# A change to a kernel

A Trainium2 kernel in Tile. Each change is traced through the code before it is run; then its result is given, and at the end why.

## The inputs

From the reference program:

~~~python
D_MODEL = 1024
BATCH = 1
SEQ = 256
DEPTH = 1
MEM_LEN = 256
D_CONV = D_MODEL
CONV_KERNEL = 31
D_SHORT = D_MODEL
SHORT_KERNEL = 3
D_POOL = D_MODEL
POOL_WINDOWS = (2, 4, 8, 16)
N_POOL_GROUPS = 4
POOL_GROUP = D_POOL // N_POOL_GROUPS
N_BRANCHES = 3
D_IN_PROJ = 2 * D_CONV + 3 * D_SHORT + D_POOL + N_BRANCHES * D_MODEL
N_XHEADS = 4
XHEAD_DIM = D_MODEL // N_XHEADS
N_EXPERTS = 32
TOP_K = 4
D_EXPERT = D_MODEL
SWIGLU_LIMIT = 7.0
SWIGLU_ALPHA = 1.702
EXPERT_BLOCK = 128
DEEPNORM_ALPHA = float((2 * DEPTH) ** 0.25)
DEEPNORM_BETA = float((8 * DEPTH) ** -0.25)
LN_EPS = 1e-5
kernel_name = "hybrid_conv_pool_xattn_moe_deepnorm"
~~~

The reference program's inputs, by name, type and shape:

~~~text
x: float32 [1, 256, 1024]
mem: float32 [1, 256, 1024]
mem_ln_g: float32 [1024]
mem_ln_b: float32 [1024]
w_in: float32 [1, 1024, 9216]
b_in: float32 [1, 9216]
conv_a_w: float32 [1, 31, 1024]
conv_a_b: float32 [1, 1024]
ln_a_g: float32 [1, 1024]
ln_a_b: float32 [1, 1024]
w_a_out: float32 [1, 1024, 1024]
b_a_out: float32 [1, 1024]
conv_b_w: float32 [1, 3, 1024]
w_b_out: float32 [1, 1024, 1024]
pool_w: float32 [1, 4, 256, 256]
pool_scale: float32 [1, 1024]
w_mix_out: float32 [1, 1024, 1024]
ln1_g: float32 [1, 1024]
ln1_b: float32 [1, 1024]
w_xq: float32 [1, 1024, 1024]
w_xk: float32 [1, 1024, 1024]
w_xv: float32 [1, 1024, 1024]
w_xo: float32 [1, 1024, 1024]
ln2_g: float32 [1, 1024]
ln2_b: float32 [1, 1024]
router_w: float32 [1, 1024, 32]
router_b: float32 [1, 32]
w_gu: float32 [1, 32, 1024, 2048]
b_gu: float32 [1, 32, 2048]
w_down: float32 [1, 32, 1024, 1024]
b_down: float32 [1, 32, 1024]
ln3_g: float32 [1, 1024]
ln3_b: float32 [1, 1024]
~~~

## The kernel

This version passes the check below. Parts that the changes do not touch are left out, as marked.

~~~python
from contextlib import ExitStack
from collections import deque
import numpy as np
import concourse.bass as bass
import concourse.tile as tile
from concourse import mybir
from concourse.bass import ds
from concourse._compat import with_exitstack
FP = mybir.dt.float32
FR = mybir.dt.float32r
BF = mybir.dt.bfloat16
I32 = mybir.dt.int32
AF = mybir.ActivationFunctionType
OP = mybir.AluOpType
AX = mybir.AxisListType.X
PSUM = bass.MemoryType.PSUM
D = 1024
T = 256
NE = 32
TAPS = 31
CAP = 64
ALPHA = float(2.0 ** 0.25)
EPS = 1e-5
LIMIT = 7.0
SWISH = 1.702
WINS = (2, 4, 8, 16)
PC = {}
_n = 0
for _name, _w in (("b_in", 72), ("conv_a", 8 * TAPS), ("conv_a_b", 8), ("ln_a_g", 8), ("ln_a_b", 8),
                  ("b_a_out", 8), ("conv_b", 24), ("pool_scale", 8), ("inv", 64), ("mem_g", 8), ("mem_b", 8),
                  ("ln2_g", 8), ("ln2_b", 8), ("router", 256), ("router_b", 32), ("b_gu", 512)):
    PC[_name] = _n
    _n += _w
NPAR = _n
NPAR1 = PC["router"]
NATIVE_IN = ()
POOL_AFTER = (3, 6)
def dense_order():
# ... lines 39 to 42 left out
    for i in range(8):
        o += [("in", 24 + i), ("in", 32 + i), ("in", 16 + i)]
        if i in POOL_AFTER:
            o.append(("pool", POOL_AFTER.index(i)))
    o += [("xv", (kp, 0)) for kp in range(4)]
    for i in range(8):
        o += [("b_out", i), ("in", 56 + i), ("in", 64 + i)]
    o += [("in", 48 + i) for i in range(8)]
    o += [("xk", i) for i in range(8)]
    o += [("a_out", i) for i in range(8)]
    o += [("mix", (kp, h)) for h in range(2) for kp in range(4)]
    o += [("xv", (kp, 1)) for kp in range(4)]
    o += [("xq", i) for i in range(8)]
    o += [("xo", (0, 0)), ("xo", (0, 1)), ("xo", (1, 0)), ("xo", (1, 1)),
          ("xo", (2, 0)), ("xo", (3, 0)), ("xo", (2, 1)), ("xo", (3, 1))]
    return o
ORDER = dense_order()
NU = len(ORDER)
NATIVE = {u for u, (k, a) in enumerate(ORDER) if k in ("xk", "xv") or (k == "in" and a in NATIVE_IN)}
RA, RE, RB = 5, 4, 12
UW = 2048
NR = RA + RE + RB
NW = NE * 12
RING_AT = tuple(range(28, 28 + 4 * 2 * RA, 4)) + tuple(range(106, 106 + 3 * 2 * RE, 3))
SLACK = 4
AHEAD = 4
ASLACK = 0
EARLY_BG = True
MEM_AT = 8
class Paced:
    def __init__(self, engine, clock, key):
        self._e, self._c, self._k = engine, clock, key
    def __getattr__(self, name):
        f = getattr(self._e, name)
        def call(*args, **kw):
            o = kw.get("out", args[0] if args else None)
            n = 1
            for x in o.shape[1:]:
                n *= x
            if self._k == "pe":
                rate = n / 2400.0
                if name == "transpose":
                    t = rate * 2
                else:
                    t = rate if args[1].dtype == FR else 4 * rate
            elif self._k == "act":
                t = 0.2 + n / 1400.0
            else:
                src = kw.get("in_", args[1] if len(args) > 1 else None)
                if name in ("bn_stats", "tensor_reduce"):
                    n = 1
                    for x in src.shape[1:]:
                        n *= x
                fast = name in ("tensor_scalar", "tensor_copy")
                t = 0.13 + n * (0.00052 if fast else 0.00104)
            self._c[self._k] += t
            return f(*args, **kw)
        return call
@with_exitstack
def trunk(ctx, tc, xT, xn, mem, wd, wm, bdn, par, rows, out, upto=None):
    nc = tc.nc
    clock = {"pe": 6.0, "dve": 4.0, "act": 4.0, "step": 0, "hold": 0}
    POOL, SP = nc.gpsimd, nc.sync
    PE, DVE, ACT = (Paced(e, clock, k) for e, k in ((nc.tensor, "pe"), (nc.vector, "dve"), (nc.scalar, "act")))
    ctx.enter_context(tc.manual_schedule())
    perm = ctx.enter_context(tc.tile_pool(name="perm", bufs=1))
    ringA = ctx.enter_context(tc.tile_pool(name="ringA", bufs=1))
    dense = ExitStack()
    early = ExitStack()
    ep = early.enter_context(tc.tile_pool(name="early", bufs=1, side="right"))
    bp = dense.enter_context(tc.tile_pool(name="big", bufs=1))
    big = {k: None for k in range(9)}
    dp = dense.enter_context(tc.tile_pool(name="dense", bufs=1))
    pp = dense.enter_context(tc.tile_pool(name="dpsum", bufs=1, space=PSUM))
    def slot(k, shape, dt, name):
        return bp.tile(shape, dt, name=name, tag=f"b{k}")
    raw, whi, wlo = {}, {}, {}
    LOOK = 2
    def load(u):
        raw[u] = dp.tile([128, D], FP, name="raw", tag="raw", bufs=3)
        SP.dma_start(out=raw[u], in_=wd[u])
    x_lo = slot(0, [128, 8, T], FR, "x_lo")
    aconv = slot(1, [128, 8, T], FP, "aconv")
    bu_hi = slot(2, [128, 8, T], FR, "bu_hi")
    K = slot(3, [128, 8, T], FP, "K")
    pool1 = slot(4, [128, 2, 4, T], FR, "pool1")
    x_hi = slot(5, [128, 8, T], FR, "x_hi")
    bu_lo = slot(6, [128, 8, T], FR, "bu_lo")
    pool0 = slot(7, [128, 2, 4, T], FR, "pool0")
    pooled = [pool0, pool1]
    memT = slot(8, [128, 8, T], FP, "memT")
    x_raw = ep.tile([128, 8, T], FP, name="x_raw", tag="x_raw")
    cprod = ep.tile([128, 8, T], FP, name="cprod")
# ... lines 136 to 141 left out
    pt = perm.tile([128, NPAR], FP, name="par")
    SP.dma_start(out=pt[:, :NPAR1], in_=par[:, :NPAR1])
    load(2)
    memn = ep.tile([128, 2, D], FP, name="memn", tag="e1")
    def mem_load():
        SP.dma_start(out=memn, in_=mem.rearrange("(c p) d -> p c d", p=128))
    def pc(name, j, n=1):
        return pt[:, PC[name] + j:PC[name] + j + n]
    jp = dp.tile([128, 128], I32, name="jp", tag="z5")
    POOL.iota(jp, pattern=[[1, 128]], base=0, channel_multiplier=-1)
    ident = perm.tile([128, 128], FP, name="ident")
    DVE.tensor_scalar(ident, jp, 0.0, None, op0=OP.is_equal)
    ones = perm.tile([128, 128], FP, name="ones")
    DVE.memset(ones, 1.0 / D)
    dummy = perm.tile([128, 1], FP, name="dummy")
    eps = perm.tile([128, 1], FP, name="eps")
    DVE.memset(eps, EPS)
    onesb = perm.tile([128, 128], BF, name="onesb")
    DVE.memset(onesb, 1.0)
    below = perm.tile([128, 128], BF, name="below")
    DVE.tensor_scalar(below, jp, 0.0, None, op0=OP.is_gt)
    slots = perm.tile([128, CAP], FP, name="slots")
    POOL.iota(slots, pattern=[[1, CAP]], base=1, channel_multiplier=0, allow_small_or_imprecise_dtypes=True)
    def split(hi, lo, src):
        ACT.activation(hi, src, AF.Copy)
        DVE.tensor_tensor(lo, src, hi, op=OP.subtract)
    pend = []
    def split_late(hi, lo, src):
        pend.append(lambda: split(hi, lo, src))
    def run_pend():
        while pend:
            pend.pop(0)()
    def split_raw(u):
        if u in NATIVE:
            return
        whi[u] = dp.tile([128, D], FR, name="whi", tag="whi", bufs=3)
        wlo[u] = dp.tile([128, D], FR, name="wlo", tag="wlo", bufs=3)
        split(whi[u], wlo[u], raw[u])
    def tmp(name, dt=FP, w=T):
        return dp.tile([128, w], dt, name=name, tag="t1", bufs=6)
    def pd(name="pd"):
        return pp.tile([128, 512], FP, name=name, tag="pd", bufs=5)
    def ptile(name="pt"):
        return pp.tile([128, 512], FP, name=name, tag="pt", bufs=3)
    def mm_ch(u, hi, lo, rw):
        p = pd()[:, :T]
        if u in NATIVE:
            w = raw[u].rearrange("p (k c) -> p k c", k=8)
            for k in range(8):
                PE.matmul(p, w[:, k, :], rw[:, k, :], start=(k == 0), stop=(k == 7))
        else:
            h = whi[u].rearrange("p (k c) -> p k c", k=8)
            l = wlo[u].rearrange("p (k c) -> p k c", k=8)
            for k in range(8):
                PE.matmul(p, h[:, k, :], hi[:, k, :], start=(k == 0), stop=False)
                PE.matmul(p, h[:, k, :], lo[:, k, :], start=False, stop=False)
                PE.matmul(p, l[:, k, :], hi[:, k, :], start=False, stop=(k == 7))
        return p
    def mm_tok(u, acc, hi, lo, rw, kp, first, last):
        for c in range(2):
            for k in range(2):
# ... lines 203 to 206 left out
                if u in NATIVE:
                    PE.matmul(acc[c], rw[:, kk, ts], raw[u][:, ws], start=s, stop=e)
                else:
                    PE.matmul(acc[c], hi[:, kk, ts], whi[u][:, ws], start=s, stop=False)
                    PE.matmul(acc[c], hi[:, kk, ts], wlo[u][:, ws], start=False, stop=False)
                    PE.matmul(acc[c], lo[:, kk, ts], whi[u][:, ws], start=False, stop=e)
    bg = deque()
    later = {}
    def run_bg(limit):
        while urgent and clock["dve"] < limit:
            urgent.popleft()()
        while clock["dve"] < limit and conv_step():
            pass
        while bg and clock["dve"] < limit and clock["step"] >= clock["hold"]:
            fn, hold = bg.popleft()
            fn()
            if hold:
                clock["hold"] = clock["step"] + hold
    def flush_bg():
        while conv_step():
            pass
        while bg:
            bg.popleft()[0]()
    def bgadd(fn, hold=0):
        bg.append((fn, hold))
    def at(key, fn):
        later.setdefault(key, []).append(fn)
    def ln_rows(pool, j, **kw):
        r = pool.tile([128, 2, D], FP, name=f"rows{j}", **kw)
        for a in range(2):
            POOL.dma_start(out=r[:, a, :], in_=rows[2 * j + a:2 * j + a + 1, :].to_broadcast([128, D]))
        return r
    def ln_tiles(n):
        st = perm.tile([128, 2, 2, 6], FP, name=f"st{n}", tag="ln_st")
        mv = perm.tile([128, 2, 2], FP, name=f"mv{n}", tag="ln_mv")
        rs = perm.tile([128, 3, 2], FP, name=f"rs{n}", tag="ln_rs")
        return st, mv, rs
    def ln_part(t, c, h, st):
        DVE.bn_stats(out=st[:, c, h, :], in_=t[:, c, h * 512:(h + 1) * 512])
    def ln_scale(c, st, mv, rs, shift):
        c0, c1 = (c, c + 1) if c is not None else (0, 2)
        for k in range(c0, c1):
            DVE.bn_aggr(out=mv[:, k, :], in_=st[:, k])
        ACT.activation(rs[:, 0, c0:c1], mv[:, c0:c1, 1], AF.Sqrt, bias=eps)
        DVE.reciprocal(rs[:, 1, c0:c1], rs[:, 0, c0:c1])
        if shift:
            DVE.scalar_tensor_tensor(rs[:, 2, c0:c1], mv[:, c0:c1, 0], -1.0, rs[:, 1, c0:c1],
                                     op0=OP.mult, op1=OP.mult)
    def ln_apply(o, t, c, mv, rs, g, b):
        DVE.scalar_tensor_tensor(t[:, c, :], t[:, c, :], mv[:, c, 0:1], g, op0=OP.subtract, op1=OP.mult)
        DVE.scalar_tensor_tensor(o[:, c, :], t[:, c, :], rs[:, 1, c:c + 1], b, op0=OP.mult, op1=OP.add)
    def ln_unit(o, t, c, mv, rs, act):
        if act:
            ACT.activation(o[:, c, :], t[:, c, :], AF.Identity, scale=rs[:, 1, c:c + 1], bias=rs[:, 2, c:c + 1])
        else:
            DVE.tensor_scalar(o[:, c, :], t[:, c, :], mv[:, c, 0:1], rs[:, 1, c:c + 1],
                              op0=OP.subtract, op1=OP.mult)
    def transposed(src, evac):
        for j in range(4):
            p = ptile("tr").rearrange("p (d t) -> p d t", d=2)
            for c in range(2):
                for d in range(2):
                    k = 2 * j + d
                    PE.transpose(p[:, d, c * 128:(c + 1) * 128], src[:, c, k * 128:(k + 1) * 128], ident)
            evac(j, p)
    def mem_norm():
        st, mv, rs = ln_tiles(0)
        for c in range(2):
            for h in range(2):
                ln_part(memn, c, h, st)
        ln_scale(None, st, mv, rs, True)
        for c in range(2):
            ln_unit(memn, memn, c, mv, rs, True)
    def mem_transpose():
        def ev(j, p):
            for d in range(2):
                k = 2 * j + d
                ACT.activation(memT[:, k, :], p[:, d, :], AF.Identity, scale=pc("mem_g", k), bias=pc("mem_b", k))
        transposed(memn, ev)
    upad = [ep.tile([128, TAPS - 1 + T], FP, name=f"u{i}") for i in range(8)]
    for i in range(8):
        POOL.memset(upad[i][:, :TAPS - 1], 0.0)
    prods = {"n": 0}
    def conv_first(i):
        for j in (i, i + 1):
            ACT.activation(aconv[:, j, :], upad[j][:, 0:T], AF.Identity, bias=pc("conv_a_b", j),
                           scale=pc("conv_a", j * TAPS))
    def conv_prod(i, k):
        n = prods["n"]
        prods["n"] += 1
        if n == 0:
            prods["buf"] = [cprod, ep.tile([128, 8, T], FP, name="cprod", tag="x_raw")]
        n %= 8
        t = prods["buf"][n // 4][:, 2 * (n % 4):2 * (n % 4) + 2, :]
        for j in range(2):
            ACT.activation(t[:, j, :], upad[i + j][:, k:k + T], AF.Identity, scale=pc("conv_a", (i + j) * TAPS + k))
        prods[i, k] = t
    def conv_tap(i, k):
        if (i, k) in prods:
            a = aconv[:, i:i + 2, :]
            DVE.tensor_tensor(a, a, prods.pop((i, k)), op=OP.add)
            return
        for j in (i, i + 1):
            a = aconv[:, j, :]
            DVE.scalar_tensor_tensor(a, upad[j][:, k:k + T], pc("conv_a", j * TAPS + k), a, op0=OP.mult, op1=OP.add)
    ready, active, plan = deque(), deque(), deque()
    def conv_pair(i):
        ready.append((i, deque(range(TAPS))))
    def conv_plan():
        while len(active) < 2 and ready:
            active.append(ready.popleft())
        if active:
# ... lines 319 to 327 left out
    def conv_step():
        while len(plan) <= AHEAD and (active or ready):
            conv_plan()
        if not plan:
            return False
        i, k = plan.popleft()
        if k:
            conv_tap(i, k)
        if k == TAPS - 1:
            conv_sum(i)
        return True
    an_hi = an_lo = None
    csum = {}
    def conv_sum(i):
        if i == 0:
            csum["s"] = perm.tile([128, T], FP, name="csum", tag="lgT")
            DVE.tensor_tensor(csum["s"], aconv[:, 0], aconv[:, 1], op=OP.add)
        else:
            for j in range(2):
                DVE.tensor_tensor(csum["s"], csum["s"], aconv[:, i + j], op=OP.add)
    def ln_a():
# ... lines 349 to 353 left out
        def red(src):
            box["p"] = ptile("mean")[:, :T]
            PE.matmul(box["p"], ones, src(), start=True, stop=True)
        def center():
            for h in range(2):
                s = slice(4 * h, 4 * h + 4)
                DVE.tensor_tensor(aconv[:, s], aconv[:, s], box["p"][:, None, :].to_broadcast([128, 4, T]),
                                  op=OP.subtract)
                ACT.activation(sq[:, s], aconv[:, s], AF.Square)
        def tree():
            DVE.tensor_tensor(sq[:, 0:2], sq[:, 0:2], sq[:, 2:4], op=OP.add)
            DVE.tensor_tensor(sq[:, 4:6], sq[:, 4:6], sq[:, 6:8], op=OP.add)
            DVE.tensor_tensor(sq[:, 0:2], sq[:, 0:2], sq[:, 4:6], op=OP.add)
            DVE.tensor_tensor(sq[:, 0], sq[:, 0], sq[:, 1], op=OP.add)
        def fin():
            std = tmp("std")
            ACT.activation(std, box["p"], AF.Sqrt, bias=eps)
            DVE.reciprocal(std, std)
            box["r"] = std
        def quarter(h):
            s = slice(2 * h, 2 * h + 2)
            DVE.tensor_tensor(aconv[:, s], aconv[:, s], box["r"][:, None, :].to_broadcast([128, 2, T]), op=OP.mult)
            for i in range(2 * h, 2 * h + 2):
                ACT.activation(sq[:, i, :], aconv[:, i, :], AF.Sigmoid, bias=pc("ln_a_b", i), scale=pc("ln_a_g", i))
                DVE.tensor_scalar(aconv[:, i, :], aconv[:, i, :], pc("ln_a_g", i), pc("ln_a_b", i),
                                  op0=OP.mult, op1=OP.add)
        def finish(h):
            s = slice(2 * h, 2 * h + 2)
            DVE.tensor_tensor(aconv[:, s], aconv[:, s], sq[:, s], op=OP.mult)
            split(an_hi[:, s], an_lo[:, s], aconv[:, s])
        bgadd(lambda: red(lambda: csum["s"]))
        bgadd(center)
        bgadd(tree, 1)
        bgadd(lambda: red(lambda: sq[:, 0]))
        bgadd(fin)
        bgadd(lambda: quarter(0))
        for h in range(1, 4):
            bgadd(lambda h=h: quarter(h))
            bgadd(lambda h=h: finish(h - 1))
        bgadd(lambda: finish(3))
    PADW = 16
    wpad = [dp.tile([128, 2, PADW + T], FP, name=f"wp{i}", tag=f"z{i}") for i in (0, 1, 2, 5)]
# ... lines 396 to 399 left out
    def flush_urgent():
        while urgent:
            urgent.popleft()()
    def pool_in(c, p):
        g, j = divmod(c, 2)
        cur = wpad[3 * (g % 2)]
        ACT.activation(cur[:, j, PADW:], p, AF.Identity, bias=pc("b_in", 40 + c))
        if j == 0:
            return
# ... lines 409 to 411 left out
        def grow(k, n):
            src, dst = box["src"], wpad[1 + n % 2]
            DVE.tensor_tensor(dst[:, :, PADW:], src[:, :, PADW:], src[:, :, PADW - k:PADW - k + T], op=OP.add)
            box["src"] = dst
        def fin():
            src = box["src"]
            pf = box["pf"] = dp.tile([128, 2, T], FP, name="pf", tag="z4")
            DVE.scalar_tensor_tensor(pf, src[:, :, PADW:], 1.0 / win, cur[:, :, PADW:], op0=OP.mult, op1=OP.subtract)
            inv = pc("inv", g * 16, win)
            DVE.tensor_tensor(pf[:, :, :win], src[:, :, PADW:PADW + win],
                              inv[:, None, :].to_broadcast([128, 2, win]), op=OP.mult)
            DVE.tensor_tensor(pf[:, :, :win], pf[:, :, :win], cur[:, :, PADW:PADW + win], op=OP.subtract)
        def out():
            l = (g % 2) * 2
            split(pooled[g // 2][:, 0, l:l + 2], pooled[g // 2][:, 1, l:l + 2], box["pf"])
        k, n = 1, 0
        while k < win:
            urgent.append(lambda k=k, n=n: grow(k, n))
            k, n = 2 * k, n + 1
        urgent.append(fin)
        urgent.append(out)
    def mm_pool(u, h):
# ... lines 434 to 436 left out
        for j in range(4):
            p = pd()[:, :T]
            for k in range(2):
                s = (j // 2) * 2 + k
                PE.matmul(p, wh[:, j, k], pooled[h][:, 0, s], start=(k == 0), stop=False)
                PE.matmul(p, wh[:, j, k], pooled[h][:, 1, s], start=False, stop=False)
                PE.matmul(p, wl[:, j, k], pooled[h][:, 0, s], start=False, stop=(k == 1))
            c = 4 * h + j
            ACT.activation(m[:, c, :], p, AF.Identity, scale=pc("pool_scale", c))
    cpt = dp.tile([128, 2, 2 + T], FP, name="cp", tag="z3")
    POOL.memset(cpt[:, :, :2], 0.0)
    hold = {}
    def ev_gate_c(i, p):
        t = tmp("gc")
        ACT.activation(t, p, AF.Identity, bias=pc("b_in", 24 + i))
        hold["gc"] = t
    def ev_v(i, p):
        cv = cpt[:, i % 2, :]
        DVE.scalar_tensor_tensor(cv[:, 2:], p, pc("b_in", 32 + i), hold["gc"], op0=OP.add, op1=OP.mult)
        t = tmp("c3")
        w = lambda k: pc("conv_b", i * 3 + k)
        ACT.activation(t, cv[:, 0:T], AF.Identity, scale=w(0))
        DVE.scalar_tensor_tensor(t, cv[:, 1:1 + T], w(1), t, op0=OP.mult, op1=OP.add)
        DVE.scalar_tensor_tensor(t, cv[:, 2:2 + T], w(2), t, op0=OP.mult, op1=OP.add)
        hold["c3"] = t
    def ev_gate_b(i, p):
        t = tmp("bu")
        DVE.scalar_tensor_tensor(t, p, pc("b_in", 16 + i), hold["c3"], op0=OP.add, op1=OP.mult)
        split_late(bu_hi[:, i, :], bu_lo[:, i, :], t)
    state = {}
    def ev_q(i, p):
        h, j = divmod(i, 2)
        if j == 0:
            state["q", h] = dp.tile([128, 2, T], FP, name="q", tag=f"z{h % 2}")
        ACT.activation(state["q", h][:, j, :], p, AF.Copy, scale=1.0 / 16.0)
    def scores(h):
        q = state["q", h]
        sp = ptile("sc").rearrange("p (c m) -> p c m", c=2)
        for c in range(2):
            for kd in range(2):
                PE.matmul(sp[:, c, :], q[:, kd, c * 128:(c + 1) * 128], K[:, 2 * h + kd, :],
                          start=(kd == 0), stop=(kd == 1))
        mx = dp.tile([128, 4], FP, name="mx", tag="mx", bufs=2)
        DVE.tensor_reduce(out=mx[:, 0:2], in_=sp, axis=AX, op=OP.max, negate=True)
        pr = dp.tile([128, 2, T], FP, name="pr", tag=f"z{2 + h % 2}")
        for c in range(2):
            ACT.activation(pr[:, c, :], sp[:, c, :], AF.Exp, bias=mx[:, c:c + 1], accum_out=mx[:, 2 + c:3 + c])
        DVE.reciprocal(mx[:, 2:4], mx[:, 2:4])
        for c in range(2):
            DVE.tensor_scalar(pr[:, c, :], pr[:, c, :], mx[:, 2 + c:3 + c], None, op0=OP.mult)
        state["pr", h] = pr
    def prob_t(h):
        p = ptile("prT").rearrange("p (m t) -> p m t", m=2)
        for mc in range(2):
            for c in range(2):
                PE.transpose(p[:, mc, c * 128:(c + 1) * 128], state["pr", h][:, c, mc * 128:(mc + 1) * 128], ident)
        t = dp.tile([128, 2, T], FP, name="prTs", tag=f"z{4 + h % 2}")
        ACT.activation(t, p, AF.Copy)
        state["prT", h] = t
    def pv(h):
        t = state["prT", h]
        p = ptile("pv").rearrange("p (d t) -> p d t", d=2)
        for d in range(2):
            c0 = h * 256 + d * 128
            for mc in range(2):
                PE.matmul(p[:, d, :], state["V"][:, mc, c0:c0 + 128], t[:, mc, :], start=(mc == 0), stop=(mc == 1))
        split(state["o_hi"][:, 2 * h:2 * h + 2, :], state["o_lo"][:, 2 * h:2 * h + 2, :], p)
# ... lines 504 to 506 left out
    def router_fold():
        wb = tmp("wb").rearrange("p (k e) -> p k e", k=8)
        sh3 = [128, 8, NE]
        sw = tmp("sw")[:, :2 * NE].rearrange("p (a e) -> p a e", a=2)
        DVE.tensor_tensor(wb, rw, pc("ln2_b", 0, 8)[:, :, None].to_broadcast(sh3), op=OP.mult)
        DVE.tensor_tensor(rw, rw, pc("ln2_g", 0, 8)[:, :, None].to_broadcast(sh3), op=OP.mult)
        for a, src in enumerate((rw, wb)):
            DVE.tensor_reduce(out=sw[:, a, :], in_=src.rearrange("p k e -> p e k"), axis=AX, op=OP.add)
        state["sw"] = sw
    def router_sums():
        p = ptile("sw")[:, :2 * NE].rearrange("p (a e) -> p a e", a=2)
        PE.matmul(p, ones, state["sw"], start=True, stop=True)
        DVE.tensor_scalar(swg[:, 0, :], p[:, 0, :], float(D), None, op0=OP.mult)
        DVE.scalar_tensor_tensor(swg[:, 1, :], p[:, 1, :], float(D), pc("router_b", 0, NE), op0=OP.mult, op1=OP.add)
    def router_half(h):
        x1 = state["x1"]
        if h == 0:
            state["lp"] = ptile("lgT")
        rT = {}
        for j in (2 * h, 2 * h + 1):
            p = pd("tr").rearrange("p (d t) -> p d t", d=2)
            for d in range(2):
                for c in range(2):
                    k = 2 * j + d
                    PE.transpose(p[:, d, c * 128:(c + 1) * 128], x1[:, c, k * 128:(k + 1) * 128], ident)
            rT[j] = dp.tile([128, 2, T], FP, name="rT", tag=f"z{j}")
            ACT.activation(rT[j][:, 0], p[:, 0], AF.Copy)
            if h == 1:
                ln_part(x1, j - 2, 1, state["ln"][0])
            DVE.tensor_copy(out=rT[j][:, 1], in_=p[:, 1])
        for k in range(4 * h, 4 * h + 4):
            PE.matmul(state["lp"][:NE, :T], rw[:, k, :], rT[k // 2][:, k % 2], start=(k == 0), stop=(k == 7))
    def residual(base, acc, h, c):
        s = slice(h * 512, (h + 1) * 512)
        DVE.scalar_tensor_tensor(base[:, c, s], base[:, c, s], ALPHA, acc[c], op0=OP.mult, op1=OP.add)
    ring = {}
    pools = {"ra": ringA}
    def ring_place(n):
        k = n % NR
        p, k = ("ra", k) if k < RA else ("re", k - RA) if k < RA + RE else ("rb", k - RA - RE)
        return pools[p], f"{p}{k}"
    def ring_load(n, pool, tag, parts=1):
        ring[n] = pool.tile([128, UW], FP, name="ring", tag=tag)
        w = UW // parts
        return [lambda i=i: SP.dma_start(out=ring[n][:, i * w:(i + 1) * w], in_=wm[n, :, i * w:(i + 1) * w])
                for i in range(parts)]
    def sigm(p, arg, o):
        ACT.activation(o, p, AF.Sigmoid, bias=pc("b_in", arg))
        return o
    def evac(u, kind, arg, p):
        if kind == "in":
            if arg < 8:
                state["pa"] = p
            elif arg < 16:
                i = arg - 8
                sg = sigm(p, arg, tmp("sg"))
                DVE.scalar_tensor_tensor(upad[i][:, TAPS - 1:], state["pa"], pc("b_in", i), sg,
                                         op0=OP.add, op1=OP.mult)
                if i % 2 == 1:
                    conv_pair(i - 1)
                    if i == 7:
                        ln_a()
            elif arg < 24:
                ev_gate_b(arg - 16, p)
            elif arg < 32:
                ev_gate_c(arg - 24, p)
            elif arg < 40:
                ev_v(arg - 32, p)
            elif arg < 48:
                pool_in(arg - 40, p)
            elif arg < 56:
                sigm(p, arg, state["sa"][:, arg - 48, :])
            elif arg < 64:
                sg = sigm(p, arg, tmp("sb"))
                DVE.tensor_tensor(sg, state["yb"], sg, op=OP.mult)
                state["t"] = sg
            else:
                i = arg - 64
                sg = sigm(p, arg, tmp("sc"))
                DVE.tensor_tensor(m[:, i, :], m[:, i, :], sg, op=OP.mult)
                DVE.tensor_tensor(m[:, i, :], m[:, i, :], state["t"], op=OP.add)
        elif kind == "xk":
            ACT.activation(K[:, arg, :], p, AF.Copy)
        elif kind == "b_out":
            state["yb"] = p
        elif kind == "a_out":
            t = tmp("ya")
            DVE.scalar_tensor_tensor(t, p, pc("b_a_out", arg), state["sa"][:, arg, :], op0=OP.add, op1=OP.mult)
            DVE.tensor_tensor(m[:, arg, :], m[:, arg, :], t, op=OP.add)
            split_late(state["m_hi"][:, arg, :], state["m_lo"][:, arg, :], m[:, arg, :])
        elif kind == "xq":
            ev_q(arg, p)
    operand = {"in": lambda: (x_hi, x_lo, x_raw), "xk": lambda: (None, None, memT),
               "b_out": lambda: (bu_hi, bu_lo, None), "a_out": lambda: (an_hi, an_lo, None),
               "xq": lambda: (state["x1_hi"], state["x1_lo"], None)}
    def step(u):
        kind, arg = ORDER[u]
        clock["step"] = u
        if u + LOOK + 1 < NU:
            load(u + LOOK + 1)
        if u + LOOK < NU:
            split_raw(u + LOOK)
        run_pend()
# ... lines 610 to 616 left out
        elif kind == "pool":
            mm_pool(u, arg)
        else:
            kp, h = arg
            if kp == 0:
                state["acc", h] = [pd("acc") for _ in range(2)]
            acc = state["acc", h]
            if kind == "xv":
                if arg == (0, 0):
                    state["V"] = slot(4, [128, 2, D], FP, "V")
                mm_tok(u, acc, None, None, memT, kp, kp == 0, kp == 3)
                if kp == 3:
                    for c in range(2):
                        ACT.activation(state["V"][:, c, h * 512:(h + 1) * 512], acc[c], AF.Copy)
            else:
                hi, lo = (state["m_hi"], state["m_lo"]) if kind == "mix" else (state["o_hi"], state["o_lo"])
                mm_tok(u, acc, hi, lo, None, kp, kp == 0, kp == 3)
                if kp == 3:
                    if h == 0:
                        state["ln"] = ln_tiles(1 if kind == "mix" else 2)
                    for c in range(2):
                        residual(state["x1"], acc, h, c)
                    if kind == "mix" or h == 0:
                        for c in range(2):
                            ln_part(state["x1"], c, h, state["ln"][0])
        clock["dve"] = max(clock["dve"], clock["pe"] - 3.0)
        clock["act"] = max(clock["act"], clock["pe"] - 3.0)
        for f in later.pop(("post", u), []):
            f()
        run_bg(clock["pe"] + SLACK)
    first = {ka: u for u, ka in enumerate(ORDER)}
    at(("post", MEM_AT), mem_load)
    at(("post", MEM_AT + 4), mem_norm)
    at(("post", MEM_AT + 7), mem_transpose)
    for h in range(4):
        u = first["xq", 2 * h + 1]
        at(("post", u + 1), lambda h=h: scores(h))
        at(("post", u + 3), lambda h=h: prob_t(h))
        at(("post", u + 4), lambda h=h: pv(h))
    def ln1_tail():
        x1, (st, mv, rs), r = state["x1"], state["ln"], state["rows1"]
        ln_scale(None, st, mv, rs, False)
        for c in range(2):
            ln_apply(x1, x1, c, mv, rs, r[:, 0, :], r[:, 1, :])
    def ln1_transpose():
        hi = slot(1, [128, 8, T], FR, "x1_hi")
        lo = slot(2, [128, 8, T], FR, "x1_lo")
        state["x1_hi"], state["x1_lo"] = hi, lo
        transposed(state["x1"], lambda j, p: split(hi[:, 2 * j:2 * j + 2, :], lo[:, 2 * j:2 * j + 2, :], p))
    at(("post", first["mix", (3, 1)]), ln1_tail)
    at(("post", first["mix", (1, 0)]), router_fold)
    at(("post", first["mix", (3, 0)]), router_sums)
    at(("post", first["xo", (2, 1)]), lambda: router_half(0))
    def rows2_scale():
        ACT.activation(state["rows2"], state["rows2"], AF.Copy, scale=ALPHA)
    at(("post", first["xq", 6]), rows2_scale)
    def preload(func):
        ACT.activation(dummy, eps, func)
    at(("post", first["xo", (3, 0)]), lambda: preload(AF.Sqrt))
    at(("post", first["xq", 0] - 1), ln1_transpose)
    for i, s in enumerate(pieces):
        split(x_hi[:, s], x_lo[:, s], x_raw[:, s])
        if i == 0:
            split_raw(0)
    split_raw(1)
    for u in range(NU):
        kind, arg = ORDER[u]
        if u in RING_AT:
            n, i = divmod(RING_AT.index(u), 2)
            if i == 0:
                halves = ring_load(n, *ring_place(n), 2)
            halves[i]()
        if u == 12:
            SP.dma_start(out=pt[:, NPAR1:], in_=par[:, NPAR1:])
        if (kind, arg) == ("pool", 0):
            m = ep.tile([128, 8, T], FP, name="m", tag="e1")
        if (kind, arg) == ("in", 48):
            state["sa"] = slot(7, [128, 8, T], FP, "sa")
        if (kind, arg) == ("a_out", 0):
            flush_bg()
            state["m_hi"] = slot(2, [128, 8, T], FR, "m_hi")
            state["m_lo"] = slot(6, [128, 8, T], FR, "m_lo")
        if (kind, arg) == ("mix", (0, 0)):
            early.close()
            pools["re"] = ctx.enter_context(tc.tile_pool(name="ringE", bufs=1, side="right", reuse_waits="tile"))
            state["x1"] = slot(7, [128, 2, D], FP, "x1")
            POOL.dma_start(out=state["x1"], in_=xn.rearrange("(c p) d -> p c d", p=128))
            state["rows1"] = ln_rows(bp, 0, tag="b0")
        if (kind, arg) == ("xq", 0):
            state["rows2"] = ln_rows(bp, 1, tag="b8")
            state["o_hi"] = slot(5, [128, 8, T], FR, "o_hi")
            state["o_lo"] = slot(6, [128, 8, T], FR, "o_lo")
        step(u)
    x1, (st, mv, rs) = state["x1"], state["ln"]
    router_half(1)
    for c in range(2):
        DVE.bn_aggr(out=mv[:, c, :], in_=st[:, c])
    lgT = perm.tile([NE, T], FP, name="lgT", tag="lgT")
    ACT.activation(rs[:, 0, :], mv[:, :, 1], AF.Sqrt, bias=eps)
    ACT.activation(lgT, state["lp"][:NE, :T], AF.Copy)
    r2 = state["rows2"]
    dense.close()
    pools["rb"] = ctx.enter_context(tc.tile_pool(name="ringB", bufs=1, reuse_waits="tile"))
    mw = ctx.enter_context(tc.tile_pool(name="moew", bufs=1, reuse_waits="tile"))
    mq = ctx.enter_context(tc.tile_pool(name="mpsum", bufs=1, space=PSUM, reuse_waits="tile"))
    def fetch(n, now=True):
        if n < NW and n not in ring:
            todo = ring_load(n, *ring_place(n), 2 if n == NW - 1 else 1)
            if not now:
                return todo
            for f in todo:
                f()
        return []
    first_loads = [fetch(n, False) for n in range(RA + RE, NR)]
    for n in [*range(8), *range(9, RB), 8]:
        for f in first_loads[n]:
            f()
    yn = mw.tile([128, 2, D], FP, name="yn", tag="yn")
    DVE.reciprocal(rs[:, 1, :], rs[:, 0, :])
    DVE.scalar_tensor_tensor(rs[:, 2, :], mv[:, :, 0], -1.0, rs[:, 1, :], op0=OP.mult, op1=OP.mult)
    lbase = spare[:, 1]
    for c in range(2):
        DVE.scalar_tensor_tensor(lbase[:, c, :], swg[:, 0, :], rs[:, 2, c:c + 1], swg[:, 1, :], op0=OP.mult, op1=OP.add)
    for c in range(2):
        ln_unit(yn, x1, c, mv, rs, True)
    def misc(name="mi"):
        return mq.tile([128, 512], FP, name=name, tag="mi")
    acc = [[mq.tile([128, 512], FP, name=f"acc{c}{h}") for h in range(2)] for c in range(2)]
    lq = misc("lg")
    for c in range(2):
        PE.transpose(lq[:, c * NE:(c + 1) * NE], lgT[:, c * 128:(c + 1) * 128], ident[:NE, :NE])
    sh = [128, 2, NE]
    def rt(name, dt=FP, shape=None):
        return mw.tile(shape or sh, dt, name=name)
    PADE = 16
    rtmp = mw.tile([128, 512], FP, name="rtmp", tag="act")
    w = 2 * (PADE + NE)
    eqp = [rtmp[:, i * w:(i + 1) * w].rearrange("p (c e) -> p c e", c=2) for i in range(3)]
# ... lines 755 to 758 left out
    for c in range(2):
        DVE.scalar_tensor_tensor(lg[:, c, :], lq[:, c * NE:(c + 1) * NE], rs[:, 1, c:c + 1], lbase[:, c, :],
                                 op0=OP.mult, op1=OP.add)
    m8 = rt("m8", shape=[128, 2, 8])
    for c in range(2):
        DVE.max(out=m8[:, c, :], in_=lg[:, c, :])
    v4 = m8[:, :, 3:4].to_broadcast(sh)
    eq = eqp[0][:, :, PADE:]
    DVE.tensor_tensor(eq, lg, v4, op=OP.is_equal)
    DVE.tensor_tensor(gt, lg, v4, op=OP.is_gt)
    ngm = rt("ngm", shape=[128, 2])
    left = rt("left", shape=[128, 2])
    between = [lambda: DVE.tensor_scalar(ngm, m8[:, :, 0], -1.0, None, op0=OP.mult),
               lambda: DVE.tensor_reduce(out=left, in_=gt, axis=AX, op=OP.add),
               lambda: None,
               lambda: DVE.tensor_scalar(left, left, -1.0, 4.0, op0=OP.mult, op1=OP.add), lambda: None]
    src, k, n = eqp[0], 1, 0
    while k < NE:
# ... lines 777 to 781 left out
    for c in range(2):
        ACT.activation(ex[:, c, :], lg[:, c, :], AF.Exp, bias=ngm[:, c:c + 1])
    preload(AF.Sigmoid)
    DVE.tensor_tensor(sel, src[:, :, PADE:], left[:, :, None].to_broadcast(sh), op=OP.is_le)
    DVE.tensor_tensor(sel, sel, eq, op=OP.mult)
    selb = rt("selb", BF)
    DVE.tensor_tensor(selb, sel, gt, op=OP.add)
    pq = misc("pos")
    PE.matmul(pq[:, 0:NE], below, selb[:, 0, :], start=True, stop=True)
    PE.matmul(pq[:, NE:2 * NE], onesb, selb[:, 0, :], start=True, stop=False)
    PE.matmul(pq[:, NE:2 * NE], below, selb[:, 1, :], start=False, stop=True)
    PE.matmul(pq[:, 2 * NE:3 * NE], onesb, selb[:, 0, :], start=True, stop=False)
    PE.matmul(pq[:, 2 * NE:3 * NE], onesb, selb[:, 1, :], start=False, stop=True)
    posm = rt("posm")
    DVE.scalar_tensor_tensor(posm, pq[:, :2 * NE].rearrange("p (c e) -> p c e", c=2), 1.0, selb,
# ... lines 797 to 800 left out
    def finish_routing():
        DVE.tensor_copy(out=cmx, in_=pq[0:1, 2 * NE:3 * NE])
        DVE.tensor_tensor(ex, ex, selb, op=OP.mult)
        DVE.tensor_reduce(out=left, in_=ex, axis=AX, op=OP.add)
        DVE.reciprocal(left, left)
        DVE.tensor_tensor(gates, ex, left[:, :, None].to_broadcast(sh), op=OP.mult)
        DVE.tensor_copy(out=cnt[:, :NE], in_=cmx)
        DVE.tensor_reduce(out=cmx[:, 0:1], in_=cmx, axis=AX, op=OP.max)
        DVE.tensor_copy(out=cnt[:, NE:], in_=cmx[:, 0:1])
    def hpt():
        return mq.tile([128, 512], FP, name="hp", tag="hp", bufs=2)
    def ypt():
        return mq.tile([128, 512], FP, name="yp", tag="yp")
    def onehot(g):
        s4 = [128, 2, 2, CAP]
        G = mw.tile(s4, FP, name="G", tag="G")
        DVE.tensor_tensor(G, posm[:, :, 2 * g:2 * g + 2][:, :, :, None].to_broadcast(s4),
                          slots[:, None, None, :].to_broadcast(s4), op=OP.is_equal)
        xg = mw.tile([128, 8, 2 * CAP], FP, name="xg", tag="xg", bufs=2)
        return xg, G
    def gather(xg, G, p, k0, n):
        p = p.rearrange("p (d t) -> p d t", d=4)
        for k in range(k0, k0 + n):
            for c in range(2):
                PE.matmul(p[:, k % 4, :], yn[:, c, k * 128:(k + 1) * 128], G[:, c].rearrange("p a b -> p (a b)"),
                          start=(c == 0), stop=(c == 1))
        for k in range(k0, k0 + n):
            if k % 2 == 0:
                ACT.activation(xg[:, k, :], p[:, k % 4, :], AF.Identity, scale=pc("ln2_g", k), bias=pc("ln2_b", k))
            else:
                DVE.tensor_scalar(xg[:, k, :], p[:, k % 4, :], pc("ln2_g", k), pc("ln2_b", k),
                                  op0=OP.mult, op1=OP.add)
    def spread(g, G):
        s4 = [128, 2, 2, CAP]
        Gg = mw.tile(s4, FP, name="Gg", tag="sg")
        DVE.tensor_tensor(Gg, G, gates[:, :, 2 * g:2 * g + 2][:, :, :, None].to_broadcast(s4), op=OP.mult)
        p = misc("gtp")[:, :T].rearrange("p (c t) -> p c t", c=2)
        for c in range(2):
            PE.transpose(p[:, c, :], Gg[:, c].rearrange("p a b -> p (a b)"), ident)
        GT = mw.tile([128, 2, 128], FP, name="GT", tag="GT")
        ACT.activation(GT, p, AF.Copy)
        return GT
    def up_part(hp, xs, w, ks):
        wv = w.rearrange("p (k h c) -> p k h c", h=2, c=512)
        for i, kk in enumerate(ks):
            for h in range(2):
                PE.matmul(hp[64 * h:64 * h + 64, :], xs(kk), wv[:, i, h, :], start=(kk == 0), stop=(kk == 7))
    def act_half(hs, bias, act, b):
        hT = misc("hT").rearrange("p (q h t) -> p q h t", q=4, h=2)
        for q in range(4):
            PE.transpose(hT[:, q].rearrange("p a b -> p (a b)"), hs[:, q * 128:(q + 1) * 128], ident)
        hb = mw.tile([128, 4, 2, CAP], FP, name="hb", tag="hb")
        DVE.tensor_tensor(hb, hT, bias.rearrange("p (q h) -> p q h", h=2)[:, :, :, None]
                          .to_broadcast([128, 4, 2, CAP]), op=OP.add)
        sg = mw.tile([128, 4, CAP], FP, name="sg", tag="sg")
        DVE.tensor_scalar(hb[:, :, 0, :], hb[:, :, 0, :], LIMIT, None, op0=OP.min)
        ACT.activation(sg, hb[:, :, 0, :], AF.Sigmoid, scale=SWISH)
        DVE.tensor_scalar(hb[:, :, 1, :], hb[:, :, 1, :], LIMIT, -LIMIT, op0=OP.min, op1=OP.max)
        DVE.scalar_tensor_tensor(hb[:, :, 1, :], hb[:, :, 1, :], 1.0, hb[:, :, 0, :], op0=OP.add, op1=OP.mult)
        DVE.tensor_tensor(act[:, 4 * b:4 * b + 4, :], hb[:, :, 1, :], sg, op=OP.mult)
    def down(yp, act, w, fs):
        wv = w.rearrange("p (k h c) -> p k h c", h=2, c=512)
        for i, f in enumerate(fs):
            for h in range(2):
                PE.matmul(yp[64 * h:64 * h + 64, :], act[:, f, :], wv[:, i, h, :], start=(f == 0), stop=(f == 7))
    def evac_h(hp):
        hs = mw.tile([128, 512], FP, name="hs", tag="hs")
        ACT.activation(hs, hp, AF.Copy)
        return hs
    def evac_y(ys, yp, po):
        ACT.activation(ys[po:po + 64, 0:512], yp[0:64, :], AF.Copy)
        DVE.tensor_copy(out=ys[po:po + 64, 512:1024], in_=yp[64:128, :])
    def new_ys(name="ys"):
        return mw.tile([128, D], FP, name=name, tag="ys")
    def scatter(GTp, ys, rows_):
        for c in range(2):
            for h in range(2):
                PE.matmul(acc[c][h], GTp[:rows_, c, :], ys[:rows_, h * 512:(h + 1) * 512], start=False, stop=False)
    groups = {0: onehot(0)}
    finish_routing()
    bd = mw.tile([NE, D], FP, name="bd", tag="ys")
    POOL.dma_start(out=bd, in_=bdn)
    yf = mw.tile([128, D], FP, name="yf", tag="xg", bufs=2)
    yf = [[yf[:, :512], yf[:, 512:]], [mw.tile([128, 512], FP, name="yf", tag=t) for t in ("hb", "hs")]]
# ... lines 885 to 889 left out
    def acc_residual(c):
        for h in range(2):
            PE.matmul(acc[c][h], ident, yf[c][h], start=True, stop=False)
    def acc_bias():
        gp = misc("gT")
        for c in range(2):
            PE.transpose(gp[:NE, c * 128:(c + 1) * 128], gates[:, c, :], ident)
        gT = perm.tile([NE, T], FP, name="gT", tag="lgT")
        ACT.activation(gT, gp[:NE, :T], AF.Copy)
        for c in range(2):
            for h in range(2):
                PE.matmul(acc[c][h], gT[:, c * 128:(c + 1) * 128], bd[:, h * 512:(h + 1) * 512],
                          start=False, stop=False)
    def overflow():
        kw = dict(min_val=0, max_val=T, skip_runtime_bounds_check_because="a count of tokens")
        top = nc.values_load(cnt[0:1, NE:NE + 1], **kw)
        wv = wm.rearrange("(e u) p c -> e u p c", u=12)
        bg = pt[:, PC["b_gu"]:PC["b_gu"] + 512].rearrange("p (e n) -> p e n", e=NE)
        with tc.If(top > CAP):
            with tc.For_i(0, NE, 1) as e:
                ce = nc.values_load(cnt[0:1, ds(e, 1)], **kw)
                for j in range(1, T // CAP):
                    with tc.If(ce > CAP * j):
                        over_block(e, j, wv, bg)
    def over_block(e, j, wv, bg):
        col = mw.tile([128, 20], FP, name="col", tag="col")
        DVE.tensor_scalar(col[:, 0:2], posm[:, :, ds(e, 1)].rearrange("p c e -> p (c e)"), float(-CAP * j), None,
                          op0=OP.add)
        DVE.tensor_copy(out=col[:, 2:4], in_=gates[:, :, ds(e, 1)].rearrange("p c e -> p (c e)"))
        DVE.tensor_copy(out=col[:, 4:20], in_=bg[:, ds(e, 1), :].rearrange("p e n -> p (e n)"))
        G = mw.tile([128, 2, CAP], FP, name="Go", tag="Go")
# ... lines 921 to 923 left out
        xo = mw.tile([128, 512], FP, name="xgo", tag="hb")
# ... lines 925 to 931 left out
        act = mw.tile([128, 8, CAP], FP, name="act", tag="act")
        def piece(u, k):
            w = new_ys("wo")
            SP.dma_start(out=w, in_=wv[ds(e, 1), u, :, k * 1024:(k + 1) * 1024].rearrange("e p c -> (e p) c"))
            return w
# ... lines 937 to 945 left out
        Gg = mw.tile(s3, FP, name="Ggo", tag="sg")
# ... lines 947 to 950 left out
        GT = mw.tile([CAP, 2, 128], FP, name="GTo", tag="hs")
# ... lines 952 to 957 left out
    for e in range(NE):
# ... lines 959 to 967 left out
        act = mw.tile([128, 8, CAP], FP, name="act", tag="act")
        hp0, hp1 = hpt(), hpt()
        def up(hp, b, q):
            n = n0 + 4 * b + q
            up_part(hp, xs, ring[n], (2 * q, 2 * q + 1))
            fetch(n + NR)
        def dn(q):
            n = n0 + 8 + q
            down(yp, act, ring[n], (2 * q, 2 * q + 1))
            fetch(n + NR)
# ... lines 978 to 1007 left out
        if i == 0:
            GT = spread(g, G)
# ... lines 1010 to 1013 left out
        if e == NE - 1:
            GTlo = mw.tile([64, 2, 128], FP, name="GTlo", tag="Go")
            DVE.tensor_copy(out=GTlo, in_=GT[64:128])
            r3 = mw.tile([128, 2, D], FP, name="rows3", tag="yn")
# ... lines 1018 to 1024 left out
        if e == NE - 1:
            yl_ys = mw.tile([128, 512], FP, name="yl_ys", tag="hs")
# ... lines 1027 to 1034 left out
    st, mv, rs = ln_tiles(3)
    o3 = [mw.tile([128, D], FP, name="o3", tag="xg", bufs=2) for _ in range(2)]
# ... lines 1037 to 1056 left out
def col_units(w):
    n = w.shape[1] // 128
    return np.asarray(w).reshape(8, 128, n, 128).transpose(2, 1, 0, 3).reshape(n, 128, 1024)
def row_units(w):
    return {(kp, h): np.ascontiguousarray(
        w[kp * 256:(kp + 1) * 256, h * 512:(h + 1) * 512].reshape(2, 128, 512).transpose(1, 0, 2)).reshape(128, 1024)
        for kp in range(4) for h in range(2)}
def pack(i):
    f = {k: np.asarray(v) for k, v in i.items()}
    x, mem = f["x"][0], f["mem"][0]
# ... lines 1067 to 1081 left out
    def col(v, n):
        return np.asarray(v).reshape(n, 128).T
    def chw(w, taps):
        return w.reshape(taps, 8, 128).transpose(2, 1, 0).reshape(128, 8 * taps)
# ... lines 1086 to 1100 left out
def kernel(**inputs):
# ... lines 1102 to 1105 left out
    for name, a in pack(inputs):
        a = np.ascontiguousarray(a)
        arrays[f"in_{name}"] = a
        args.append(nc.dram_tensor(f"in_{name}", a.shape, mybir.dt.from_np(a.dtype), kind="ExternalInput").ap())
    args.append(nc.dram_tensor("out_0", (T, D), FP, kind="ExternalOutput").ap())
# ... lines 1111 to 1115 left out
~~~

## The check

Each version is built for the chip and then run in the instruction-level simulator with its race detector on. The run must end, and the outputs must be finite and agree with the reference within bounds. A version can fail by a data race, a semaphore race, a deadlock, NaN or inf, wrong values, a read of memory that it has not written, or a refusal by the build. The simulator fills memory that was never written with NaN and refuses most reads of bytes that still belong to an earlier tile. Tile gives a tile its slot at its first write; tiles of one tag take their slots in the order in which the code first writes them, while other ready work may be reordered; a deadlock over slots is found when the kernel is built.

## Change 1, to the kernel above

~~~diff
--- before.py
+++ after.py
@@ -62,6 +62,10 @@
 RA, RE, RB = 5, 4, 12
 UW = 2048
 NR = RA + RE + RB
+BIG = tuple(f"b{i}" for i in range(9))
+RB_TAGS = BIG[:7] + ("rb0", "rb1", "rb2") + BIG[7:]
+RB_AT = (NU - 13, NU - 12) + tuple(range(NU - 7, NU))
+RB_AT = RB_AT[:len(RB_AT) // 2 * 2]
 NW = NE * 12
 RING_AT = tuple(range(28, 28 + 4 * 2 * RA, 4)) + tuple(range(106, 106 + 3 * 2 * RE, 3))
 SLACK = 4
@@ -110,7 +114,7 @@
     dense = ExitStack()
     early = ExitStack()
     ep = early.enter_context(tc.tile_pool(name="early", bufs=1, side="right"))
-    bp = dense.enter_context(tc.tile_pool(name="big", bufs=1))
+    bp = ctx.enter_context(tc.tile_pool(name="big", bufs=1))
     big = {k: None for k in range(9)}
     dp = dense.enter_context(tc.tile_pool(name="dense", bufs=1))
     pp = dense.enter_context(tc.tile_pool(name="dpsum", bufs=1, space=PSUM))
@@ -269,20 +273,38 @@
                     k = 2 * j + d
                     PE.transpose(p[:, d, c * 128:(c + 1) * 128], src[:, c, k * 128:(k + 1) * 128], ident)
             evac(j, p)
-    def mem_norm():
-        st, mv, rs = ln_tiles(0)
-        for c in range(2):
+    def mem_norm(u):
+        st, mv, rs = mem_ln = [perm.tile([128] + list(x.shape[1:]), FP, name=f"mem{i}")
+                               for i, x in enumerate(ln_tiles(0))]
+        def stats(c):
             for h in range(2):
                 ln_part(memn, c, h, st)
-        ln_scale(None, st, mv, rs, True)
+            DVE.bn_aggr(out=mv[:, c, :], in_=st[:, c])
+        def root():
+            ACT.activation(rs[:, 0, :], mv[:, :, 1], AF.Sqrt, bias=eps)
+        def scale():
+            DVE.reciprocal(rs[:, 1, :], rs[:, 0, :])
+            DVE.scalar_tensor_tensor(rs[:, 2, :], mv[:, :, 0], -1.0, rs[:, 1, :], op0=OP.mult, op1=OP.mult)
+        def turn(j):
+            p = ptile("tr").rearrange("p (d t) -> p d t", d=2)
+            for c in range(2):
+                for d in range(2):
+                    k = 2 * j + d
+                    PE.transpose(p[:, d, c * 128:(c + 1) * 128], memn[:, c, k * 128:(k + 1) * 128], ident)
+            def ev():
+                for d in range(2):
+                    k = 2 * j + d
+                    ACT.activation(memT[:, k, :], p[:, d, :], AF.Identity, scale=pc("mem_g", k), bias=pc("mem_b", k))
+            at(("post", u + 12 + j), ev)
+        at(("post", u), mem_load)
+        at(("post", u + 4), lambda: stats(0))
+        at(("post", u + 5), lambda: stats(1))
+        at(("post", u + 7), root)
+        at(("post", u + 8), scale)
         for c in range(2):
-            ln_unit(memn, memn, c, mv, rs, True)
-    def mem_transpose():
-        def ev(j, p):
-            for d in range(2):
-                k = 2 * j + d
-                ACT.activation(memT[:, k, :], p[:, d, :], AF.Identity, scale=pc("mem_g", k), bias=pc("mem_b", k))
-        transposed(memn, ev)
+            at(("post", u + 9 + c), lambda c=c: ln_unit(memn, memn, c, mv, rs, True))
+        for j in range(4):
+            at(("post", u + 11 + j), lambda j=j: turn(j))
     upad = [ep.tile([128, TAPS - 1 + T], FP, name=f"u{i}") for i in range(8)]
     for i in range(8):
         POOL.memset(upad[i][:, :TAPS - 1], 0.0)
@@ -540,11 +562,15 @@
         s = slice(h * 512, (h + 1) * 512)
         DVE.scalar_tensor_tensor(base[:, c, s], base[:, c, s], ALPHA, acc[c], op0=OP.mult, op1=OP.add)
     ring = {}
-    pools = {"ra": ringA}
+    pools = {}
     def ring_place(n):
         k = n % NR
-        p, k = ("ra", k) if k < RA else ("re", k - RA) if k < RA + RE else ("rb", k - RA - RE)
-        return pools[p], f"{p}{k}"
+        if k < RA:
+            return ringA, f"ra{k}"
+        if k < RA + RE:
+            return pools["re"], f"re{k - RA}"
+        tag = RB_TAGS[k - RA - RE]
+        return (bp if tag in BIG else pools["rb"]), tag
     def ring_load(n, pool, tag, parts=1):
         ring[n] = pool.tile([128, UW], FP, name="ring", tag=tag)
         w = UW // parts
@@ -645,9 +671,7 @@
             f()
         run_bg(clock["pe"] + SLACK)
     first = {ka: u for u, ka in enumerate(ORDER)}
-    at(("post", MEM_AT), mem_load)
-    at(("post", MEM_AT + 4), mem_norm)
-    at(("post", MEM_AT + 7), mem_transpose)
+    mem_norm(MEM_AT)
     for h in range(4):
         u = first["xq", 2 * h + 1]
         at(("post", u + 1), lambda h=h: scores(h))
@@ -686,6 +710,11 @@
             if i == 0:
                 halves = ring_load(n, *ring_place(n), 2)
             halves[i]()
+        if u in RB_AT:
+            n, i = divmod(RB_AT.index(u), 2)
+            if i == 0:
+                rb_halves = ring_load(RA + RE + n, *ring_place(RA + RE + n), 2)
+            rb_halves[i]()
         if u == 12:
             SP.dma_start(out=pt[:, NPAR1:], in_=par[:, NPAR1:])
         if (kind, arg) == ("pool", 0):
@@ -727,10 +756,8 @@
             for f in todo:
                 f()
         return []
-    first_loads = [fetch(n, False) for n in range(RA + RE, NR)]
-    for n in [*range(8), *range(9, RB), 8]:
-        for f in first_loads[n]:
-            f()
+    for n in range(RA + RE, NR):
+        fetch(n)
     yn = mw.tile([128, 2, D], FP, name="yn", tag="yn")
     DVE.reciprocal(rs[:, 1, :], rs[:, 0, :])
     DVE.scalar_tensor_tensor(rs[:, 2, :], mv[:, :, 0], -1.0, rs[:, 1, :], op0=OP.mult, op1=OP.mult)
~~~

### Trace

1. The diff, in its order.
- Constants: `BIG`, `RB_TAGS` (12 tags: b0..b6, rb0..rb2, b7, b8), `RB_AT`.
- `bp` moves from `dense` to `ctx`, so tags b0..b8 outlive `dense.close()`.
- `mem_norm(u)`: three new `perm` tiles mem0..mem2; the norm and the transposes of `memn` are spread over steps; `mem_transpose` goes.
- `ring_place`: the last 12 ring places use `bp` or `pools["rb"]`.
- The `at` calls become `mem_norm(MEM_AT)`.
- Main loop: half loads of ring 9.. at the steps in `RB_AT`.
- After the dense part: loads in plain order through `fetch(n)`, replacing `first_loads`.

2. Step numbers. The first lines of `dense_order` are left out. The printed lines cover "in" 16..39 and 48..71, so the head holds the other 24 "in" units if each occurs once. Then NU = 24+26+4+24+8+8+8+8+4+8+8 = 130. Mix is 102..109, xv 110..113, xq 114..121, xo 122..129. The tail positions relative to NU are printed in any case. `RB_AT` has nine entries and `[:len // 2 * 2]` keeps eight: 117, 118, 123..128. So n = 0..3 gives ring 9..12 on b0, b1, b2, b3, each with both halves. `RING_AT` shares 118, 124 and 127, but keeps its own `halves`; the new code uses `rb_halves`. No half is lost.

3. Does an early load overwrite a live big buffer?
- b0 at 117: the last printed holder is `rows1`, read in `ln1_tail` after 109.
- b1 at 123: `x1_hi`, last read by xq 7 at 121.
- b2 at 125: `x1_lo`, the same last reader.
- b3 at 127: `K`, last read by `scores(3)` after 122.

The slots of `an_hi` and `an_lo` are set in left-out lines of `ln_a`; their printed reader, a_out, ends before 102. Tile's release waits for every accessor, so an early DMA waits in SP's queue. Could that queue starve PE? The b1 load at 123 waits for PE at 121, whose raw unit was requested at 118. It closes without a cycle.

4. `RB_AT` needs only `bp`, because tags b0..b3 are in `BIG`; `pools["rb"]` is not looked up before it exists. `pools["re"]` is set at mix (0,0), step 102, before the first re load at 106. `pools = {}` drops "ra", and `ring_place` returns `ringA` directly.

5. Loads after the dense part: `fetch` skips rings 9..12 (`n not in ring`) and issues 13..20 on b4, b5, b6, rb0, rb1, rb2, b7, b8. `V` in b4 is last read by `pv(3)` after 125. `o_hi` and `o_lo` in b5 and b6 are last read at 129. All those raws are already queued on SP.

6. b7 holds `x1`, and `ln_unit(yn, x1, ...)` stands after the fetch. Is the DMA a race or a slot deadlock? The new tile's first write must wait for the release of `x1`, which counts all its accessors, later ones included. SP then waits on ACT. ACT needs `rs` from DVE, and DVE needs `mv`; `router_half(1)` on PE also reads `x1`. None of these needs an SP load queued behind b7. So the reads proceed and the DMA follows. The old order had the same need: its ring pool was created after `dense.close()` while `x1` was still to be read.

7. b8 holds `rows2`, kept as `r2`. Its read lies in left-out lines near `yf` or later. The b8 load is the last of the batch, and ring 0..19 stand before it. Expert 0 uses ring 0..11 and expert 1 starts on 12; ring 20 is first used late in expert 1's down part. `bd` comes through the POOL queue. If `r2` is read around `yf`, as its place suggests, no SP load behind b8 is needed first. The exact line cannot be checked.

8. Ring reuse: ring 30 takes the tag of ring 9 (30 % 21 = 9), b0, and its load is issued by `fetch(n + NR)` just after the matmuls that read ring 9. The mapping is one tag per residue, and 12 tags cover 9..20 once each. Sizes: UW × 4 = 8192 bytes, equal to 8 × 256 × 4. All the big-tag shapes match.

9. Pool nesting. On the left are `perm`, `ringA`, `bp`, `dp`; `dense.close()` closes `pp` and `dp`, the top one. `ringB` then starts where `dp` did, above 72 KiB of `bp`, with three slots of 8 KiB. That is 96 KiB, as the earlier 12 slots took. `dp` tiles such as `rT` are read by `router_half(1)` before the close in code, and the new pool has `reuse_waits="tile"`.

10. Memory norm. `ln_tiles(0)` now makes tiles only for their shapes; they are never written, so they take no slot, and `ln_tiles(1)` writes that tag first. mem0..mem2 have distinct names. Order: load 8, stats 12 and 13, root 15, scale 16, units 17 and 18, turns 19..22, evacuations 20..23. `stats` writes both columns of `mv` before `root` reads `mv[:, :, 1]`. `scale` writes `rs[:, 1]` and `rs[:, 2]` before `ln_unit` reads them. Every turn follows both units.

11. Is `ev` ever lost? `turn(j)` runs after step 19+j and registers key 20+j, still in the future, where turn(j+1) already stands. So turn(1) runs, then ev(0). At most two transpose tiles are live of three "pt" banks. A "mean" tile of `ln_a` could be the third, but turn(j+2) follows ev(j), and `run_bg` reaches `bg` only when the conv is drained, about 120 pair taps of roughly 0.7 us against about 66 us of PE clock by step 23. `p` is bound within each call, so each `ev` has its own bank; its reader is ordered by Tile.

12. `memn` shares tag e1 with `m`, created at pool 0 (step 36 by the count above, at least 13 printed units after the head). The last turn is at 22. `memT` is complete at 23, and xv (0,0) comes at 50. `memT` in b8 is read until xk and the xv units of the second half (113), before `rows2` at 114. No early read.

13. Space. Visible `perm`: 5120+512+512+32+32+256+256+256+1024+96+32+32 = 8160 bytes. `ringA` is 40960 and `bp` 73728. `dp` is 36864+6144+8704+2080+2048+64 = 55904. `ep` is 24576+9216 = 33792. The sum is 212544, before hidden `spare` and `swg`. The new tiles add 96+32+32 = 160, giving 212704 against about 208 KiB. With at least 256 for `swg` and 512 for `spare`, if both are in `perm`, even the passing code would exceed 208 KiB, so either their home or the usable size differs (the Trainium skill's SBUF page gives about 208 KiB). The margin is unknown and the growth is 160 bytes; this stays a real though small risk of a refusal.

14. Operands: `bn_aggr`, `reciprocal` and the Sqrt keep SBUF operands and legal engines. The evacuation reads PSUM on ACT.

15. Weighing: no certain fault appears. The riskiest access is the ring load into b7 over `x1` before `ln_unit(yn, x1, ...)` in code; the release of `x1` closes it, helped by b7 and b8 coming last in `RB_TAGS`. What remains is the 160 bytes and the unseen read of `r2`. The forecast is a pass.

Verdict before the run: it passes the check (chance of passing: 80 in 100).

### Result

The version passed the check.

## Why change 1 passed

A near version read memory that it had not written, or went out of bounds:

~~~text
RuntimeError: Attempt to read data for sbuf tensor ring_4177 (id: 463) accessed memory that's potentially conflicting with
  - rows0_3815 (line 239, id: 409)
~~~

From that version to this one:

~~~diff
--- before.py
+++ after.py
@@ -714,6 +714,6 @@
             n, i = divmod(RB_AT.index(u), 2)
             if i == 0:
-                halves = ring_load(RA + RE + n, *ring_place(RA + RE + n), 2)
-            halves[i]()
+                rb_halves = ring_load(RA + RE + n, *ring_place(RA + RE + n), 2)
+            rb_halves[i]()
         if u == 12:
             SP.dma_start(out=pt[:, NPAR1:], in_=par[:, NPAR1:])
~~~

The version passed the check. It could most easily have broken where two load schedules cross. With `NU` = 130 (the head of `dense_order` is left out; 24 units are inferred there), `RB_AT` is 117, 118, 123 to 128, and `RING_AT` also holds 118, 124 and 127. The `RING_AT` block runs first in a step.

In the near version both blocks used `halves`. At 117 it held ring 9's two loads and issued the first. At 118 `RING_AT` replaced it with ring 7's, so the `RB_AT` block's `halves[i]()` with i = 1 issued ring 7's second half. Ring 9's second half was never issued. Step 124 lost ring 10's second half to ring 8 in the same way.

Ring 9 has tag b0, where `ln_rows(bp, 0, tag="b0")` had put `rows0`. The message names a `ring` tile read over `rows0`, so the tile is ring 9, likely read by expert 0's `dn(1)` (`n0` is left out). The rule is the checker's, and the message shows it applied here: most reads, this matmul's among them, must not meet bytes still belonging to an earlier tile.

Here `rb_halves[i]()` keeps the second closure across step 118, so all 2048 columns are written. On a chip the near version would multiply by stale bytes in place of weights (not run).

The trace in hindsight. The forecast was right. Step 2 decided it: it found the shared steps 118, 124 and 127 and closed them with `rb_halves`. Step 15 instead ranked the b7 load over `x1` as riskiest.

Step 7 is false in "ring 20 is first used late in expert 1's down part": ring 20 is `n0 + 8 + q` with n0 = 12 and q = 0, the first of the four down units. Step 12 is false in "at least 13 printed units after the head": 12 printed units precede pool 0 there, at index 36.

The result settles step 13's doubt for the build: the 160 bytes fit. It also settles for this check the unseen read of `r2` in step 7 and the unseen slots of `an_hi` and `an_lo` in step 3. Steps 2, 3, 7 and 13 rested partly on left-out lines.

To carry over. When a second schedule of split loads is added to one loop, list the steps both schedules share, and check that the closures held between a first and a second half are not overwritten by the other block.
